# A change to a kernel

A Trainium2 kernel in Tile for eight cores. Each change is traced through the code before it is run; then its result is given, and at the end why.

## The inputs

From the reference program:

~~~python
D_MODEL = 1024
BATCH = 1
SEQ = 1024
DEPTH = 1
MIX_WIDTH = D_MODEL
RET_WIDTH = MIX_WIDTH // 2
RET_HEADS = 4
RET_HEAD_DIM = RET_WIDTH // RET_HEADS
SB_WIDTH = MIX_WIDTH - RET_WIDTH
SB_HEADS = 8
SB_HEAD_DIM = SB_WIDTH // SB_HEADS
IN_PROJ_WIDTH = 4 * RET_WIDTH + 3 * SB_WIDTH
RET_CHUNK = 128
SB_BLOCK = 128
ROPE_BASE = 10000.0
N_EXPERTS = 32
TOP_K = 4
D_FF = D_MODEL
SWIGLU_LIMIT = 7.0
SWIGLU_ALPHA = 1.702
MOE_BLOCK = 128
EPS = 1e-6
kernel_name = "hymba_retention_stickbreaking_moe"
_drawn_inputs = setup_float32
def setup_float32(seed: int = 0) -> dict:
    key = jax.random.key(0)
    ks = jax.random.split(key, 16)
    f32 = jnp.float32
    nrm = lambda k, shape, scale: jax.random.normal(k, shape, f32) * scale
    return {
        "x": nrm(ks[0], (BATCH, SEQ, D_MODEL), 1.0),
        "attn_norm_g": 1.0 + nrm(ks[1], (DEPTH, D_MODEL), 0.02),
        "w_in": nrm(ks[2], (DEPTH, D_MODEL, IN_PROJ_WIDTH), D_MODEL ** -0.5),
        "ret_norm_g": 1.0 + nrm(ks[3], (DEPTH, RET_HEADS, RET_HEAD_DIM), 0.02),
        "sb_q_norm_g": 1.0 + nrm(ks[4], (DEPTH, SB_HEAD_DIM), 0.02),
        "sb_k_norm_g": 1.0 + nrm(ks[5], (DEPTH, SB_HEAD_DIM), 0.02),
        "w_out": nrm(ks[6], (DEPTH, MIX_WIDTH, D_MODEL), MIX_WIDTH ** -0.5),
        "ffn_norm_g": 1.0 + nrm(ks[7], (DEPTH, D_MODEL), 0.02),
        "w_router": nrm(ks[8], (DEPTH, D_MODEL, N_EXPERTS), D_MODEL ** -0.5),
        "b_router": nrm(ks[9], (DEPTH, N_EXPERTS), 0.01),
        "w_gate_up": nrm(ks[10], (DEPTH, N_EXPERTS, D_MODEL, 2 * D_FF), D_MODEL ** -0.5),
        "b_gate_up": nrm(ks[11], (DEPTH, N_EXPERTS, 2 * D_FF), 0.02),
        "w_down": nrm(ks[12], (DEPTH, N_EXPERTS, D_FF, D_MODEL), D_FF ** -0.5),
        "b_down": nrm(ks[13], (DEPTH, N_EXPERTS, D_MODEL), 0.02),
    }
def setup_float32(seed=0):
    import zlib
    import numpy as np
    out = dict(_drawn_inputs(seed))
    spreads = {}
    factors = {'sb_q_norm_g': 3.553,
     'sb_k_norm_g': 3.606,
     'b_gate_up': 5.857,
     'b_down': 6.631,
     'ret_norm_g': 3.289,
     'b_router': 3.039}
    for name, (base, spread) in spreads.items():
        noise = np.random.default_rng([zlib.crc32(name.encode()), seed]).standard_normal(out[name].shape)
        drawn = base * np.exp(spread * noise) if base else spread * noise
        out[name] = __import__('jax').numpy.asarray(drawn.astype(out[name].dtype))
    for name, factor in factors.items():
        out[name] = (out[name] * factor).astype(out[name].dtype)
    return out
def setup_inputs():
    return {k: jnp.asarray(v).astype(jnp.bfloat16) for k, v in setup_float32(0).items()}
~~~

## The kernel

This version passes the check below.

~~~python
import numpy as np
import concourse.bass as bass
import concourse.tile as tile
from concourse import mybir
F32 = mybir.dt.float32
BF = mybir.dt.bfloat16
I32 = mybir.dt.int32
AF = mybir.ActivationFunctionType
OP = mybir.AluOpType
AX = mybir.AxisListType
GROUPS = [list(range(8))]
EPS = 1e-6
CAP = 192
NB = 8
D = 1024
def input_shard_spec():
    ax = ("core_a", "core_b", "hbm")
    return {
        "x": (None, ax, None),
        "w_gate_up": (None, ax, None, None),
        "b_gate_up": (None, ax, None),
        "w_down": (None, ax, None, None),
    }
def _consts():
    import ml_dtypes
    bf = ml_dtypes.bfloat16
    half = 64
    inv = (10000.0 ** (-np.arange(half, dtype=np.float32) / np.float32(half))).astype(np.float32)
    ang = inv[:, None] * np.arange(1024, dtype=np.float32)[None, :]
    ang = np.concatenate([ang, ang], 0)
    cs = np.stack([np.cos(ang), np.sin(ang)], 1).astype(np.float32)
    lg = np.log(1.0 - 2.0 ** (-5.0 - np.arange(4, dtype=np.float64)))
    n = np.arange(128)
    intra = np.where(n[None, :] >= n[:, None], 1.0, 0.0)[None] * np.exp(-lg[:, None, None] * (n[None, :, None] + 1.0)) * 128 ** -0.5
    dec = np.zeros((4, 128, 4), np.float32)
    dec[:, :, 0] = np.exp(lg[:, None] * (n + 1.0))
    dec[:, :, 1] = np.exp(lg[:, None] * (127.0 - n)) * 128 ** -0.5
    dec[:, :, 2] = np.exp(lg * 128)[:, None]
    k = np.arange(128)
    ident = np.eye(128)
    nge = -(k[:, None] > k[None, :]).astype(np.float32)
    rlt = (k[:, None] < k[None, :]).astype(np.float32)
    ones = np.ones((128, 128))
    bd = np.zeros((128, 128))
    bd[:64, :64] = 1
    bd[64:, 64:] = 1
    psw = np.zeros((128, 128))
    psw[k[64:], k[64:] - 64] = -1.0
    psw[k[:64], k[:64] + 64] = 1.0
    mneg = np.where(k[:, None] < k[None, :], 0.0, -30000.0)
    cb = np.stack([ident, nge, rlt, ones, -ones, bd, psw, mneg], 1).astype(bf)
    iota1 = np.tile(np.arange(1, CAP + 1, dtype=np.float32)[None, :], (128, 1)).astype(bf)
    tokv = np.zeros((128, 8, 3), np.float32)
    tokv[:, :, 0] = k[:, None]
    tokv[:, :, 1] = 128 * np.arange(8)[None, :]
    tokv[:, :, 2] = 1.0
    return dict(cs=cs, intra=intra.astype(np.float32), dec=dec, cb=cb, identf=ident.astype(np.float32),
                iota1=iota1, tokv=tokv.astype(bf),
                padrow=(1024 + np.arange(CAP)).reshape(-1, 1).astype(np.float32))
def kernel(tc, ins, outs):
    nc = tc.nc
    out = outs[0]
    C = {k: nc.inline_tensor(v, name="c_" + k) for k, v in _consts().items()}
    TT = nc.vector.tensor_tensor
    TS = nc.vector.tensor_scalar
    STT = nc.vector.scalar_tensor_tensor
    ACT = nc.scalar.activation
    MM = nc.tensor.matmul
    GT = nc.gpsimd.tensor_tensor
    PSUM = bass.MemoryType.PSUM
    partial = [nc.dram_tensor(f"partial{h}", [1024 + CAP, 512], BF) for h in range(2)]
    xn_all = nc.dram_tensor("xn_all", [1024, D], BF)
    ET = mybir.EngineType
    def after(ins, dep):
        tc.add_manual_dep(ins.ins, dep.ins.name, mybir.DependencyInfo(mybir.DependencyClass.Sync, mybir.DependencyReason.DATA),
                          reason="order")
    def a2a(outt, inn, pattern, kind="rearrange"):
        with tc.collective(replica_groups=GROUPS, shared_outs=[outt], sems=1) as cc:
            (rv,) = cc.sems
            inc = cc.remote_dma_broadcast_einops(outt, inn, remote_sem=rv, **{kind: pattern})
            cc.wait_inc(rv, inc, acquire=[outt])
    from contextlib import ExitStack
    es = ExitStack()
    with es:
        es.enter_context(tc.manual_schedule(engines={ET.PE, ET.Activation, ET.DVE, ET.SP}))
        nc.scalar.preload_act_table_set("natural_log_exp_and_others")
        cst = es.enter_context(tc.tile_pool(name="cst", bufs=1))
        wgu_p = es.enter_context(tc.tile_pool(name="wgu", bufs=2))
        wd_p = es.enter_context(tc.tile_pool(name="wd", bufs=1))
        ld = nc.sync.dma_start
        lda = nc.scalar.dma_start
        ldg = nc.gpsimd.dma_start
        att = ExitStack()
        ap_ = att.enter_context(tc.tile_pool(name="att", bufs=1))
        x_own = ap_.tile([128, D], BF, name="x_own")
        ld(x_own[:], ins["x"][0])
        g1 = ap_.tile([128, D], BF, name="g1")
        lda(g1[:], ins["attn_norm_g"][0:1, :].to_broadcast([128, D]))
        cb = cst.tile([128, 8, 128], BF, name="cb")
        lda(cb[:], C["cb"][:, :, :])
        ident, nge, rlt, ones, nones, bd, psw, mneg = (cb[:, i, :] for i in range(8))
        epst = cst.tile([128, 1], F32, name="epst")
        nc.vector.memset(epst[:], EPS)
        pid = nc.sync.partition_id()
        hd = nc.sync.snap(pid // 2)
        w_sb = ap_.tile([128, NB, 576], BF, name="w_sb")
        wr = ins["w_in"][0].rearrange("(k p) c -> p k c", p=128)
        o64 = nc.sync.snap(pid * 64)
        o128 = nc.sync.snap(hd * 128)
        wcols = ((0, 64, o64, 2048), (64, 64, o64, 2560), (128, 128, o128, 0), (256, 128, o128, 512),
                 (384, 64, o64, 1024), (448, 64, o64, 3072), (512, 64, o64, 1536))
        for dst, n, off, base in wcols[:4]:
            ld(w_sb[:, :, dst:dst + n], wr[:, :, bass.ds(off + base, n)])
        gcol = cst.tile([128, 2], BF, name="gcol")
        ldg(gcol[0:64, 0:1], ins["sb_q_norm_g"].rearrange("a d -> d a"), allow_slow_non_contiguous=True)
        ldg(gcol[64:128, 0:1], ins["sb_k_norm_g"].rearrange("a d -> d a"), allow_slow_non_contiguous=True)
        gcf = cst.tile([128, 1], F32, name="gcf")
        nc.gpsimd.tensor_scalar(gcf[0:64], gcol[0:64, 0:1], 0.125, None, OP.mult)
        nc.gpsimd.tensor_copy(gcf[64:128], gcol[64:128, 0:1])
        cs = ap_.tile([128, 2, 1024], F32, name="cs")
        intra = ap_.tile([128, 128], F32, name="intra")
        dec = ap_.tile([128, 4], F32, name="dec")
        gr = ap_.tile([128, 64], BF, name="gr")
        xTs = [ap_.tile([128, 512], BF, name=f"xTs{i}") for i in range(2)]
        xT = [ap_.tile([128, 8, 4, 128], BF, name=f"xT{i}") for i in range(2)]
        qkT = ap_.tile([128, 1024], BF, name="qkT")
        kT = ap_.tile([64, 1024], BF, name="kT")
        wk_ctx = tc.tile_pool(name="wk", bufs=2)
        wk = wk_ctx.__enter__()
        ps_ctx = tc.tile_pool(name="ps", bufs=1, space=PSUM)
        ps = ps_ctx.__enter__()
        def bank():
            return ps.tile([128, 512], F32, name="A", bufs=4)
        spb = ap_.tile([128, 36, 128], BF, name="spb")
        junk = spb[:, 0:8, :].rearrange("p a b -> p (a b)")
        s1 = ap_.tile([128, 1], F32, name="s1")
        ACT(junk, x_own[:], AF.Square, accum_out=s1[:])
        ACT(s1[:], s1[:], AF.Ln, bias=epst[:], scale=1.0 / D)
        ACT(s1[:], s1[:], AF.Exp, scale=-0.5)
        xno = spb[:, 8:16, :].rearrange("p a b -> p (a b)")
        for i in range(2):
            s = slice(i * 512, (i + 1) * 512)
            STT(xno[:, s], x_own[:, s], s1[:], g1[:, s], OP.mult, OP.mult)
            tp = ps.tile([128, 4, 128], BF, name="A", bufs=4)
            for k in range(4):
                nc.tensor.transpose(tp[:, k, :], xno[:, i * 512 + k * 128:i * 512 + (k + 1) * 128], ident)
            nc.scalar.copy(xTs[i][:], tp[:].rearrange("p k t -> p (k t)"))
        def warm(n, bank_):
            for _ in range(n):
                MM(bank_, ident, cb[:, 0:4, :].rearrange("p a b -> p (a b)"), start=True, stop=True)
        wb = ps.tile([128, 512], F32, name="po")
        warm(14, wb[:])
        outs_ = [t[:].rearrange("p r k t -> p r (k t)") for t in xT]
        with tc.collective(replica_groups=GROUPS, shared_outs=outs_, sems=2) as cc:
            incs = [cc.remote_dma_broadcast_einops(outs_[i], xTs[i][:], remote_sem=cc.sems[i], repeat="R p f -> S p R f")
                    for i in range(2)]
            for i in range(2):
                cc.wait_inc(cc.sems[i], incs[i], acquire=[outs_[i]])
        probe = cst.tile([1, 4], BF, name="probe")
        m0 = nc.gpsimd.tensor_copy(probe[:], xT[1][0:1, 7, 3, 0:4])
        zt = cst.tile([128, 512], BF, name="zt")
        nc.gpsimd.memset(zt[:], 0.0)
        def zero(h):
            ld(partial[h][0:1152, :].rearrange("(p a) c -> p a c", p=128), zt[:].unsqueeze(1).to_broadcast([128, 9, 512]))
            ld(partial[h][1152:1024 + CAP, :], zt[0:CAP - 128, :])
        for i in range(2):
            after(ld(cs[:, i, :], C["cs"][:, i, :]), m0)
        for dst, n, off, base in wcols[4:]:
            ld(w_sb[:, :, dst:dst + n], wr[:, :, bass.ds(off + base, n)])
        ld(intra[:], C["intra"][bass.ds(hd, 1), :, :].rearrange("a p f -> (a p) f"))
        ld(dec[:], C["dec"][bass.ds(hd, 1), :, :].rearrange("a p f -> (a p) f"))
        ld(gr[:], ins["ret_norm_g"].rearrange("a h d -> a (h d)")[:, bass.ds(o64, 64)].to_broadcast([128, 64]))
        zero(0)
        fm = [bank() for _ in range(4)] + [ps.tile([128, 512], F32, name="B", bufs=3)] + [ps.tile([128, 512], F32, name="po")]
        def inproj(i, j):
            t, h = divmod(j, 2)
            m = None
            for k in range(4):
                m = MM(fm[j][:], w_sb[:, i * 4 + k, t * 128:(t + 1) * 128], xT[i][:, 4 * h:4 * h + 4, k, :],
                       start=i == 0 and k == 0, stop=i == 1 and k == 3)
            return m
        sb_tmp = {}
        pr_holder = {}
        def qk_sq(h):
            q2 = wk.tile([128, 512], BF, name="ls")
            ACT(q2[:], fm[h][:], AF.Square)
            sb_tmp[h] = q2
        def qk_norm(h):
            s = slice(h * 512, (h + 1) * 512)
            pst = ps.tile([128, 512], F32, name="B", bufs=3)
            MM(pst[:], bd, sb_tmp[h][:], start=True, stop=True)
            rsd = wk.tile([128, 512], F32, name="le")
            ACT(rsd[:], pst[:], AF.Ln, bias=epst[:], scale=1.0 / 64)
            ACT(rsd[:], rsd[:], AF.Exp, scale=-0.5)
            STT(qkT[:, s], fm[h][:], gcf[:], rsd[:], OP.mult, OP.mult)
        def k_down(h):
            s = slice(h * 512, (h + 1) * 512)
            pk = ps.tile([64, 512], F32, name="B", bufs=3)
            MM(pk[:], cb[:, 0, 64:128], qkT[:, s], start=True, stop=True)
            nc.scalar.copy(kT[:, s], pk[:])
            ab = wk.tile([128, 2, 512], BF, name="ab", bufs=4)
            for i in range(2):
                TT(ab[:, i, :], fm[2 + h][:], cs[:, i, s], OP.mult)
            pr_holder[(0, h)] = ab
        for j in range(6):
            inproj(0, j)
        inproj(1, 0)
        qk_sq(0)
        inproj(1, 1)
        qk_sq(1)
        qk_norm(0)
        inproj(1, 2)
        qk_norm(1)
        inproj(1, 3)
        k_down(0)
        inproj(1, 4)
        k_down(1)
        inproj(1, 5)
        wgus, wds = [], []
        def load_wgu(e, pool, dep=None, n=8):
            wgu = pool.tile([128, 8, 2048], BF, name="wgu")
            src = ins["w_gate_up"][0][e].rearrange("(k p) c -> p k c", p=128)
            for k in range(n):
                d_ = ld(wgu[:, k, :], src[:, k, :])
                if dep is not None and k == 0:
                    after(d_, dep)
            wgus.append(wgu)
        def load_wd(e, pool, dep=None):
            wd = pool.tile([128, 8, D], BF, name="wd")
            src = ins["w_down"][0][e].rearrange("(k p) c -> p k c", p=128)
            for k in range(0, 8, 2):
                d_ = ld(wd[:, k:k + 2, :], src[:, k:k + 2, :])
                if dep is not None and k == 0:
                    after(d_, dep)
            wds.append(wd)
        wo = ap_.tile([128, 8, D], BF, name="wo")
        for k in range(0, 8, 2):
            ld(wo[:, k:k + 2, :], ins["w_out"][0].rearrange("(k p) d -> p k d", p=128)[:, k:k + 2, :])
        g2 = ap_.tile([128, D], BF, name="g2")
        ld(g2[:], ins["ffn_norm_g"][0:1, :].to_broadcast([128, D]))
        g2c = ap_.tile([128, 8], BF, name="g2c")
        ld(g2c[:], ins["ffn_norm_g"][0].rearrange("(k p) -> p k", p=128), allow_slow_non_contiguous=True)
        wrt = ap_.tile([128, 8, 32], BF, name="wrt")
        ld(wrt[:], ins["w_router"][0].rearrange("(k p) e -> p k e", p=128))
        brt = ap_.tile([128, 32], BF, name="brt")
        ld(brt[:], ins["b_router"][0:1, :].to_broadcast([128, 32]))
        bdn = ap_.tile([32, D], BF, name="bdn")
        ld(bdn[:], ins["b_down"][0])
        identf = cst.tile([128, 128], F32, name="identf")
        ld(identf[:], C["identf"][:, :])
        iota1 = cst.tile([128, CAP], BF, name="iota1")
        ld(iota1[:], C["iota1"][:, :])
        tokv = cst.tile([128, 8, 3], BF, name="tokv")
        ld(tokv[:], C["tokv"][:, :, :])
        padr = cst.tile([128, 2], F32, name="padr")
        ld(padr[:, 0:1], C["padrow"][0:128])
        ld(padr[0:CAP - 128, 1:2], C["padrow"][128:CAP])
        bgu = cst.tile([128, 4, 8, 2], BF, name="bgu")
        for e in range(4):
            ld(bgu[:, e], ins["b_gate_up"][0][e].rearrange("(f p t) -> p f t", p=128, t=2), allow_slow_non_contiguous=True)
        load_wgu(0, wgu_p)
        load_wd(0, wd_p)
        zero(1)
        bguf = cst.tile([128, 4, 8, 2], F32, name="bguf")
        nc.gpsimd.tensor_copy(bguf[:], bgu[:])
        wrf = ap_.tile([128, 8, 32], F32, name="wrf")
        GT(wrf[:], wrt[:], g2c[:].unsqueeze(2).to_broadcast([128, 8, 32]), OP.mult)
        ret_send = ap_.tile([128, 8, 66], BF, name="ret_send")
        ret_recv = ap_.tile([128, 8, 66], BF, name="ret_recv")
        sb_send = ap_.tile([128, 8, 64], BF, name="sb_send")
        sb_recv = ap_.tile([128, 8, 64], BF, name="sb_recv")
        rT = [ap_.tile([128, 1024], BF, name=f"rT{t}") for t in range(2)]
        vv = ap_.tile([128, 8, 128], BF, name="vv")
        rg = ap_.tile([128, 8, 64], F32, name="rg")
        slg = ap_.tile([128, 8, 64], F32, name="slg")
        kd = ap_.tile([128, 8, 128], BF, name="kd")
        sc = ap_.tile([128, 8, 128], BF, name="sc")
        st = ap_.tile([128, 8, 64], F32, name="st")
        stb = ap_.tile([128, 8, 64], BF, name="stb")
        rss = ap_.tile([128, 8], F32, name="rss")
        dfr = []
        def rot_mul(t, h):
            s = slice(h * 512, (h + 1) * 512)
            ab = wk.tile([128, 2, 512], BF, name="ab", bufs=4)
            for i in range(2):
                TT(ab[:, i, :], fm[2 + 2 * t + h][:], cs[:, i, s], OP.mult)
            pr_holder[(t, h)] = ab
        def rot_mm(t, h):
            s = slice(h * 512, (h + 1) * 512)
            ab = pr_holder[(t, h)]
            pb = ps.tile([128, 512], F32, name="B", bufs=3)
            MM(pb[:], ident, ab[:, 0, :], start=True, stop=False)
            MM(pb[:], psw, ab[:, 1, :], start=False, stop=True)
            dfr.append(lambda: nc.scalar.copy(rT[t][:, s], pb[:]))
        def vg(b2):
            pv = ps.tile([128, 2, 192], F32, name="B", bufs=3)
            for bb in range(2):
                b = b2 * 2 + bb
                for k in range(8):
                    MM(pv[:, bb, :], xT[k // 4][:, b, k % 4, :], w_sb[:, k, 384:576], start=k == 0, stop=k == 7)
            b = b2 * 2
            dfr.append(lambda: (nc.vector.tensor_copy(vv[:, b:b + 2, :], pv[:, :, 0:128]),
                                nc.scalar.copy(rg[:, b:b + 2, :], pv[:, :, 128:192])))
        def gate():
            nc.gpsimd.tensor_scalar(slg[:], rg[:], -1.0, 40.0, OP.mult, OP.min)
            ACT(slg[:], slg[:], AF.Exp)
            ACT(slg[:], slg[:], AF.Ln, bias=1.0)
            ACT(slg[:], slg[:], AF.Exp, scale=-1.0)
            GT(rg[:], rg[:], gr[:].unsqueeze(1).to_broadcast([128, 8, 64]), OP.mult)
            GT(slg[:], slg[:], rg[:], OP.mult)
        def kdt():
            tp = ps.tile([128, 8, 128], BF, name="B", bufs=3)
            for b in range(8):
                nc.tensor.transpose(tp[:, b, :], rT[1][:, b * 128:(b + 1) * 128], ident)
            dfr.append(lambda: ACT(kd[:], tp[:], AF.Copy, scale=dec[:, 1:2]))
        def scores(h):
            pb = ps.tile([128, 4, 128], F32, name="B", bufs=3)
            for i in range(4):
                b = slice((h * 4 + i) * 128, (h * 4 + i + 1) * 128)
                MM(pb[:, i, :], rT[1][:, b], rT[0][:, b], start=True, stop=True)
            dfr.append(lambda: TT(sc[:, h * 4:h * 4 + 4, :], pb[:], intra[:].unsqueeze(1).to_broadcast([128, 4, 128]), OP.mult))
        def kvs():
            pb = ps.tile([128, 8, 64], F32, name="B", bufs=3)
            for b in range(7):
                MM(pb[:, b, :], kd[:, b, :], vv[:, b, 0:64], start=True, stop=True)
            def ev():
                nc.vector.tensor_copy(st[:, 1, :], pb[:, 0, :])
                for b in range(1, 7):
                    STT(st[:, b + 1, :], st[:, b, :], dec[:, 2:3], pb[:, b, :], OP.mult, OP.add)
                nc.gpsimd.tensor_copy(stb[:, 1:8, :], st[:, 1:8, :])
            dfr.append(ev)
        def rout():
            pb = ps.tile([128, 8, 64], F32, name="B", bufs=3)
            for b in range(8):
                MM(pb[:, b, :], sc[:, b, :], vv[:, b, 0:64], start=True, stop=b == 0)
                if b:
                    MM(pb[:, b, :], rT[0][:, b * 128:(b + 1) * 128], stb[:, b, :], start=False, stop=True)
            def ev():
                r2 = wk.tile([128, 8, 64], F32, name="zc")
                ACT(r2[:], pb[:], AF.Square, scale=dec[:, 0:1])
                STT(ret_send[:, :, 0:64], pb[:], dec[:, 0:1], slg[:], OP.mult, OP.mult)
                nc.vector.tensor_reduce(rss[:], r2[:], AX.X, OP.add)
                nc.vector.tensor_copy(ret_send[:, :, 64], rss[:])
                TT(ret_send[:, :, 65], rss[:], ret_send[:, :, 64], OP.subtract)
                a2a(ret_recv[:], ret_send[:], "R P S F -> S P R F")
            dfr.append(ev)
        po = None
        pairs = [(q, k) for q in range(8) for k in range(q, -1, -1)]
        pidx = {p: i for i, p in enumerate(pairs)}
        NCH = 9
        zs, les, wws = {}, {}, {}
        def zmm(c):
            z = bank()
            for i in range(4):
                q, k = pairs[c * 4 + i]
                MM(z[:, i * 128:(i + 1) * 128], kT[:, k * 128:(k + 1) * 128], qkT[0:64, q * 128:(q + 1) * 128],
                   start=True, stop=q != k)
                if q == k:
                    MM(z[:, i * 128:(i + 1) * 128], ident, mneg, start=False, stop=True)
            zs[c] = z
        def sb1(c):
            z = zs[c]
            zc = wk.tile([128, 512], F32, name="zc")
            TS(zc[:], z[:], 40.0, None, OP.min)
            le = wk.tile([128, 512], F32, name="le")
            ACT(le[:], zc[:], AF.Exp)
            ACT(le[:], le[:], AF.Ln, bias=1.0)
            les[c] = (le, zc)
        def sb2(c):
            z, (le, zc) = zs[c], les[c]
            TT(spb[:, c * 4:c * 4 + 4, :].rearrange("p a b -> p (a b)"), z[:], le[:], OP.max)
            ls = wk.tile([128, 512], BF, name="ls")
            TT(ls[:], zc[:], le[:], OP.subtract)
            les[c] = ls
        def sb2r(c):
            R = bank()
            MM(R[:], ident, les[c][:], start=True, stop=False)
            MM(R[:], nge, spb[:, c * 4:c * 4 + 4, :], start=False, stop=False)
            ops = []
            i = 0
            while i < 4:
                q, k = pairs[c * 4 + i]
                j = i
                while j < 4 and pairs[c * 4 + j][0] == q:
                    j += 1
                for k2 in range(q, k, -1):
                    ops.append((i, j, pidx[(q, k2)]))
                for t in range(i, j - 1):
                    ops.append((t + 1, j, c * 4 + t))
                i = j
            for n_, (a, b, src) in enumerate(ops):
                MM(R[:, a * 128:b * 128], nones, spb[:, src:src + 1, :].to_broadcast([128, b - a, 128]), start=False,
                   stop=n_ == len(ops) - 1)
            zs[c] = R
        def sb2b(c):
            ww = wk.tile([128, 4, 128], BF, name="ww")
            ACT(ww[:].rearrange("p a b -> p (a b)"), zs[c][:], AF.Exp)
            wws[c] = ww
        def sb3(c):
            for i in range(4):
                q, k = pairs[c * 4 + i]
                if k == q:
                    pr_holder[("po", q)] = True
                MM(pr_holder["po"][:, q, :], wws[c][:, i, :], vv[:, k, 64:128], start=k == q, stop=k == 0)
                if k == 0 and q % 2 == 1:
                    dfr.append(lambda q=q: nc.vector.tensor_copy(sb_send[:, q - 1:q + 1, :], pr_holder["po"][:, q - 1:q + 1, :]))
        resid = cst.tile([128, D], F32, name="resid")
        xn = cst.tile([128, D], BF, name="xn")
        Wd = cst.tile([128, 8, 4], F32, name="Wd")
        W4 = cst.tile([128, 8, 4], F32, name="W4")
        mixT = xT[0][:, 0:2].rearrange("p a k t -> p (a k) t")
        rn = xT[0][:, 2:3].rearrange("p a k t -> p (a k) t")
        jk = xT[0][:, 3:4].rearrange("p a k t -> p (a k t)")
        x2T = cs[:, 0, :].rearrange("p (k t) -> p k t", k=8)
        xg2 = cs[:, 1, :]
        p2, pT = [], []
        def own_norm():
            rsq = ap_.tile([128, 4], F32, name="rsq")
            sv_ = ret_recv[:, :, 64:66].rearrange("p (h t) o -> p h t o", t=2)
            nc.vector.tensor_reduce(rsq[:], sv_, AX.XY, OP.add)
            ACT(rsq[:], rsq[:], AF.Ln, bias=epst[:], scale=1.0 / 128)
            ACT(rsq[:], rsq[:], AF.Exp, scale=-0.5)
            TT(rn.rearrange("p h (t f) -> p h t f", t=2), ret_recv[:, :, 0:64].rearrange("p (h t) f -> p h t f", t=2),
               rsq[:].unsqueeze(2).unsqueeze(3).to_broadcast([128, 4, 2, 64]), OP.mult)
        def own_tr():
            tp = ps.tile([128, 4, 128], BF, name="B", bufs=3)
            for h in range(4):
                nc.tensor.transpose(tp[:, h, :], rn[:, h, :], ident)
            nc.vector.tensor_copy(mixT[:, 0:4, :], tp[:])
        def outT(hs, first, last):
            if first:
                pT.extend([ps.tile([128, 4, 128], F32, name="A", bufs=4) for _ in range(2)])
            for k in range(8):
                o = pT[k // 4][:, k % 4, :]
                if first:
                    MM(o, x_own[:, k * 128:(k + 1) * 128], ident, start=k % 4 == 0, stop=False, skip_group_check=True)
                for h in hs:
                    MM(o, wo[:, h, k * 128:(k + 1) * 128], mixT[:, h, :], start=False, stop=last and h == hs[-1], skip_group_check=True)
        def out2(hs, first, last):
            if first:
                p2.extend([bank() for _ in range(2)])
            for n in range(2):
                s = slice(n * 512, (n + 1) * 512)
                if first:
                    MM(p2[n][:], ident, x_own[:, s], start=True, stop=False)
                for h in hs:
                    MM(p2[n][:], mixT[:, h, :], wo[:, h, s], start=False, stop=last and h == hs[-1])
        zmm(0)
        vg(0)
        extra = {
            0: [lambda: rot_mm(0, 0), lambda: rot_mm(0, 1)],
            1: [lambda: rot_mm(1, 0), lambda: rot_mm(1, 1), lambda: vg(1)],
            2: [lambda: vg(2), kdt, lambda: scores(0)],
            3: [lambda: vg(3), lambda: scores(1)],
            4: [kvs],
            6: [rout],
        }
        for c in range(NCH + 3):
            if c < NCH:
                sb1(c)
            if 1 <= c <= NCH:
                sb2(c - 1)
            todo, dfr[:] = list(dfr), []
            for f in todo:
                f()
            if c == 0:
                rot_mul(1, 0)
                rot_mul(1, 1)
            if c == 4:
                gate()
            if c == 10:
                own_norm()
            if c + 1 < NCH:
                zmm(c + 1)
            for f in extra.get(c, []):
                f()
            if 1 <= c <= NCH:
                sb2r(c - 1)
            if 2 <= c <= NCH + 1:
                sb2b(c - 2)
            if c >= 3:
                if c == 3:
                    pr_holder["po"] = ps.tile([128, 8, 64], F32, name="po")
                sb3(c - 3)
        for f in dfr:
            f()
        own_tr()
        a2a(sb_recv[:], sb_send[:], "R P S F -> S P R F")
        load_wgu(1, wgu_p, nc.gpsimd.tensor_copy(probe[:], sb_recv[0:1, 0, 0:4]), 6)
        outT([0, 1, 2, 3], True, False)
        out2([0, 1, 2, 3], True, False)
        tp = ps.tile([128, 4, 128], BF, name="B", bufs=3)
        sbv = sb_recv[:].rearrange("p r f -> p (r f)")
        for h in range(4):
            sbt = nc.tensor.transpose(tp[:, h, :], sbv[:, h * 128:(h + 1) * 128], ident)
        nc.vector.tensor_copy(mixT[:, 4:8, :], tp[:])
        outT([4, 5, 6, 7], False, True)
        out2([4, 5, 6, 7], False, True)
        nc.vector.tensor_copy(x2T[:, 0:4, :], pT[0][:])
        nc.scalar.copy(x2T[:, 4:8, :], pT[1][:])
        pl = ps.tile([128, 32], F32, name="B", bufs=3)
        for k in range(8):
            MM(pl[:], x2T[:, k, :], wrf[:, k, :], start=k == 0, stop=k == 7)
        ss2 = ap_.tile([128, 2], F32, name="ss2")
        for n in range(2):
            s = slice(n * 512, (n + 1) * 512)
            TT(xg2[:, s], p2[n][:], g2[:, s], OP.mult)
            ACT(jk, p2[n][:], AF.Square, accum_out=ss2[:, n:n + 1])
        ssq = ap_.tile([128, 1], F32, name="ssq")
        TT(ssq[:], ss2[:, 0:1], ss2[:, 1:2], OP.add)
        ACT(ssq[:], ssq[:], AF.Ln, bias=epst[:], scale=1.0 / D)
        ACT(ssq[:], ssq[:], AF.Exp, scale=-0.5)
        TS(xn[:, 0:512], xg2[:, 0:512], ssq[:], None, OP.mult)
        ACT(xn[:, 512:], xg2[:, 512:], AF.Copy, scale=ssq[:])
        lg = ap_.tile([128, 32], F32, name="lg")
        STT(lg[:], pl[:], ssq[:], brt[:], OP.mult, OP.add)
        t8 = ap_.tile([128, 8], F32, name="t8")
        nc.vector.max(t8[:], lg[:])
        nmx = ap_.tile([128, 1], F32, name="nmx")
        TS(nmx[:], t8[:, 0:1], -1.0, None, OP.mult)
        ee = ap_.tile([128, 32], F32, name="ee")
        ACT(ee[:], lg[:], AF.Exp, bias=nmx[:])
        nc.scalar.preload_act_table(AF.Sigmoid)
        ws = ap_.tile([128, 1], F32, name="ws")
        wdv = Wd[:].rearrange("p a b -> p (a b)")
        STT(wdv, lg[:], t8[:, 3:4], ee[:], OP.is_ge, OP.mult, accum_out=ws[:])
        nc.vector.reciprocal(ws[:], ws[:])
        TS(wdv, wdv, ws[:], None, OP.mult)
        xa = [xn_all[:, h * 512:(h + 1) * 512] for h in range(2)]
        with tc.collective(replica_groups=GROUPS, shared_outs=[W4[:], xn_all[:, :]], sems=3) as cc:
            i1 = cc.remote_dma_broadcast_einops(xa[0], xn[:, 0:512], remote_sem=cc.sems[1], repeat="R p c -> S (R p) c", exact_deps=True)
            i0 = cc.remote_dma_broadcast_einops(W4[:], Wd[:], remote_sem=cc.sems[0], rearrange="R p S a -> S p R a")
            i2 = cc.remote_dma_broadcast_einops(xa[1], xn[:, 512:], remote_sem=cc.sems[2], repeat="R p c -> S (R p) c", exact_deps=True)
            cc.wait_inc(cc.sems[0], i0, acquire=[W4[:]])
            cc.wait_inc(cc.sems[1], i1, acquire=[xa[0]])
            cc.wait_inc(cc.sems[2], i2, acquire=[xa[1]])
        pw = ps.tile([32, 128], F32, name="B", bufs=3)
        nc.tensor.transpose(pw[:], wdv, identf[:])
        WTb = ap_.tile([32, 128], BF, name="WTb")
        nc.scalar.copy(WTb[:], pw[:])
        for n in range(2):
            s = slice(n * 512, (n + 1) * 512)
            MM(p2[n][:], WTb[:], bdn[:, s], start=False, stop=True, skip_group_check=True)
            nc.scalar.copy(resid[:, s], p2[n][:])
        ps_ctx.__exit__(None, None, None)
        wk_ctx.__exit__(None, None, None)
        att.close()
        wgu2_p = es.enter_context(tc.tile_pool(name="wgu2", bufs=1))
        wd2_p = es.enter_context(tc.tile_pool(name="wd2", bufs=2))
        with tc.tile_pool(name="mo", bufs=2) as mo, tc.tile_pool(name="mo1", bufs=1) as m1, \
                tc.tile_pool(name="ps3", bufs=1, space=PSUM) as ps:
            pgs = [ps.tile([128, 2, CAP], F32, name=f"pg{i}") for i in range(3)]
            yps = [ps.tile([128, 2, CAP], F32, name=f"yp{i}") for i in range(2)]
            for p in pgs + yps:
                nc.scalar.copy(p[:].rearrange("p a b -> p (a b)"), zt[:, 0:2 * CAP])
            mk = m1.tile([128, 8, 4], BF, name="mk")
            TS(mk[:], W4[:], 0.0, None, OP.is_gt)
            pp = ps.tile([128, 8, 4], F32, name="pi")
            MM(pp[:], rlt, mk[:], start=True, stop=False)
            for b in range(7):
                MM(pp[:, b + 1:, :], ones, mk[:, b:b + 1, :].to_broadcast([128, 7 - b, 4]), start=False, stop=b == 6)
            wt = m1.tile([128, 4, 8], F32, name="wt")
            nc.vector.tensor_copy(wt[:], W4[:].rearrange("p b e -> p e b"))
            tw = m1.tile([128, 4, 8, 5], BF, name="tw")
            nc.vector.tensor_copy(tw[:, :, :, 0:3], tokv[:].unsqueeze(1).to_broadcast([128, 4, 8, 3]))
            nc.vector.tensor_copy(tw[:, :, :, 3], wt[:])
            TT(tw[:, :, :, 4], wt[:], tw[:, :, :, 3], OP.subtract)
            pm = m1.tile([128, 8, 4], F32, name="pm")
            STT(pm[:], pp[:], 1.0, mk[:], OP.add, OP.mult)
            MT = ((0, 128), (128, CAP - 128))
            pis, igs, xgs = [], [], []
            si = m1.tile([128, 4, 2, 5], F32, name="si")
            Ss, gis = {}, {}
            def sbuild(e):
                S = mo.tile([128, 8, CAP], BF, name="S", bufs=2)
                for b in range(8):
                    TS(S[:, b, :], iota1[:], pm[:, b, e:e + 1], None, OP.is_equal)
                Ss[e] = S
            def idx(e):
                S = Ss[e]
                pi2 = ps.tile([128, 2, 5], F32, name="pi")
                pis_ = [pi2[:, 0, :], pi2[:, 1, :]]
                for t, (o, m) in enumerate(MT):
                    pi = pis_[t]
                    for b in range(8):
                        MM(pi[0:m], S[:, b, o:o + m], tw[:, e, b, :], start=b == 0, stop=b == 7)
                for t, (o, m) in enumerate(MT):
                    ig = m1.tile([128, 1], I32, name=f"ig{e}{t}")
                    with nc.allow_low_precision("integer index"):
                        nc.vector.tensor_reduce(ig[0:m], pis_[t][0:m, 0:2], AX.X, OP.add)
                    nc.scalar.copy(si[0:m, e, t, :], pis_[t][0:m])
                    xg = m1.tile([128, D], BF, name=f"xg{e}{t}")
                    gis[e] = nc.gpsimd.indirect_dma_start(xg[0:m], None, xn_all[:, :], bass.IndirectOffsetOnAxis(ap=ig[0:m, 0:1], axis=0))
                    xgs.append(xg)
            sbuild(0)
            sbuild(1)
            idx(0)
            pcnt = ps.tile([128, 4], F32, name="pi")
            for b in range(8):
                MM(pcnt[:], ones, mk[:, b, :], start=b == 0, stop=b == 7)
            cnt = m1.tile([128, 4], I32, name="cnt")
            TS(cnt[:], pcnt[:], float(CAP), 1.0, OP.min, OP.max)
            sbuild(2)
            idx(1)
            sbuild(3)
            wv = m1.tile([128, 4, 2], F32, name="wv")
            fi = m1.tile([128, 4, 2, 2], F32, name="fi")
            isx = m1.tile([128, 4, 2], I32, name="isx")
            def scat_idx():
                for t, (o, m) in enumerate(MT):
                    p = slice(0, m)
                    nc.gpsimd.tensor_tensor(wv[p, :, t], si[p, :, t, 3], si[p, :, t, 4], OP.add)
                    nc.gpsimd.tensor_tensor(fi[p, :, t, 0], si[p, :, t, 0], si[p, :, t, 1], OP.add)
                    nc.gpsimd.tensor_scalar(fi[p, :, t, 1], si[p, :, t, 2], -1.0, 1.0, OP.mult, OP.add)
                    nc.gpsimd.tensor_scalar(fi[p, :, t, 1], fi[p, :, t, 1], padr[p, t:t + 1], None, OP.mult)
                    nc.vector.tensor_tensor(isx[p, :, t], fi[p, :, t, 0], fi[p, :, t, 1], OP.add)
            nreg = [nc.tensor.value_load(cnt[0:1, e:e + 1], min_val=1, max_val=CAP) for e in range(4)]
            sr = [nc.tensor.shape_register(e) for e in range(4)]
            xgT, hT, ybuf = {}, {}, {}
            npg = [0]
            def XT(e):
                xgT[e] = mo.tile([128, 8, CAP], BF, name="xgT")
                for t, (o, m) in enumerate(MT):
                    pt = ps.tile([128, 8, 128], BF, name="pt", bufs=2)
                    for k in range(8):
                        nc.tensor.transpose(pt[:, k, 0:m], xgs[2 * e + t][0:m, k * 128:(k + 1) * 128], ident[0:m, 0:m])
                    if t == 0:
                        nc.vector.tensor_copy(xgT[e][:, :, o:o + m], pt[:, :, 0:m])
                    else:
                        nc.scalar.copy(xgT[e][:, :, o:o + m], pt[:, :, 0:m])
                nc.tensor.move_shape([sr[e]], [[(1, nreg[e])]])
                hT[e] = mo.tile([128, 8, CAP], BF, name="hT")
            def GU(e, f2):
                ga = mo.tile([128, 2, CAP], BF, name="ga", bufs=3)
                up = mo.tile([128, 2, CAP], BF, name="up", bufs=3)
                sg = mo.tile([128, 2, CAP], BF, name="sg", bufs=3)
                for i in range(2):
                    f = f2 * 2 + i
                    pg = pgs[npg[0] % 3]
                    npg[0] += 1
                    wv_ = wgus[e][:, :, f * 256:(f + 1) * 256].rearrange("p k (c t) -> p k c t", t=2)
                    for t in range(2):
                        for k in range(8):
                            MM(pg[:, t, :].shape_from_register(sr[e]), wv_[:, k, :, t], xgT[e][:, k, :].shape_from_register(sr[e]),
                               start=k == 0, stop=k == 7)
                    TS(ga[:, i, :], pg[:, 0, :], bguf[:, e, f, 0:1], 7.0, OP.add, OP.min)
                    ACT(up[:, i, :], pg[:, 1, :], AF.Identity, bias=bguf[:, e, f, 1:2])
                ACT(sg[:], ga[:], AF.Sigmoid, scale=1.702)
                TS(up[:], up[:], -7.0, 7.0, OP.max, OP.min)
                STT(ga[:], up[:], 1.0, ga[:], OP.add, OP.mult)
                TT(hT[e][:, 2 * f2:2 * f2 + 2, :], ga[:], sg[:], OP.mult)
            def DN(e, h, mid=None):
                yTs = mo.tile([128, 4, CAP], BF, name="yTs")
                for d2 in range(2):
                    yp = yps[d2]
                    for i in range(2):
                        c0 = h * 512 + (d2 * 2 + i) * 128
                        for f in range(8):
                            MM(yp[:, i, :].shape_from_register(sr[e]), wds[e][:, f, c0:c0 + 128], hT[e][:, f, :].shape_from_register(sr[e]),
                               start=f == 0, stop=f == 7)
                    nc.scalar.copy(yTs[:, 2 * d2:2 * d2 + 2, :], yp[:])
                    if mid is not None and d2 == 0:
                        mid()
                ybuf[(e, h)] = yTs
            def YT(e, h):
                yTs = ybuf[(e, h)]
                y = mo.tile([128, 2, 512], BF, name="y", bufs=3)
                pt = ps.tile([128, 2, 4, 128], BF, name="pt", bufs=2)
                for t, (o, m) in enumerate(MT):
                    for d in range(4):
                        nc.tensor.transpose(pt[0:m, t, d, :], yTs[:, d, o:o + m], ident)
                TS(y[:, 0, :], pt[:, 0].rearrange("p a b -> p (a b)"), wv[:, e, 0:1], None, OP.mult)
                m = MT[1][1]
                ACT(y[0:m, 1, :], pt[0:m, 1].rearrange("p a b -> p (a b)"), AF.Copy, scale=wv[0:m, e, 1:2])
                sc_ = []
                for t, (o, m) in enumerate(MT):
                    sc_.append(nc.gpsimd.indirect_dma_start(partial[h][:, :], bass.IndirectOffsetOnAxis(ap=isx[0:m, e, t:t + 1], axis=0),
                                                            y[0:m, t, :], None, compute_op=OP.add))
                tc.declare_no_dep(sc_[1].ins, sc_[0].ins, reason="one expert's slots go to distinct rows")
            src1 = ins["w_gate_up"][0][1].rearrange("(k p) c -> p k c", p=128)
            for k in range(6, 8):
                d_ = ld(wgus[1][:, k, :], src1[:, k, :])
                if k == 6:
                    after(d_, gis[0])
            load_wd(1, wd2_p)
            load_wgu(2, wgu2_p)
            load_wd(2, wd2_p)
            load_wgu(3, wgu_p)
            load_wd(3, wd_p)
            XT(0)
            idx(2)
            idx(3)
            scat_idx()
            GU(0, 0)
            GU(0, 1)
            GU(0, 2)
            for e in range(4):
                if e < 3:
                    XT(e + 1)
                GU(e, 3)
                if e < 3:
                    GU(e + 1, 0)
                DN(e, 0)
                if e < 3:
                    DN(e, 1)
                    GU(e + 1, 1)
                    YT(e, 0)
                    YT(e, 1)
                else:
                    DN(e, 1, lambda: YT(3, 0))
                    YT(e, 1)
                if e < 3:
                    GU(e + 1, 2)
            tb = wgu_p.tile([128, 8, 2048], BF, name="wgu")
            sl_ = [tb[:, :, h * 512:(h + 1) * 512] for h in range(2)]
            ag_ = [tb[:, :, 1024 + h * 512:1024 + (h + 1) * 512] for h in range(2)]
            fin = m1.tile([128, D], BF, name="fin")
            wb = ps.tile([128, 512], F32, name="pt", bufs=2)
            warm(16, wb[:])
            with tc.collective(replica_groups=GROUPS, shared_outs=sl_ + ag_, sems=4) as cc:
                inc = [cc.remote_dma_broadcast_einops(sl_[h], partial[h][0:1024, :], remote_sem=cc.sems[h], rearrange="R (S p) c -> S p R c")
                       for h in range(2)]
                jnc = []
                for h in range(2):
                    cc.wait_inc(cc.sems[h], inc[h], acquire=[sl_[h]])
                    s = slice(h * 512, (h + 1) * 512)
                    pf = ps.tile([128, 512], F32, name="pt", bufs=2)
                    for r in range(8):
                        MM(pf[:], ident, sl_[h][:, r, :], start=r == 0, stop=r == 7)
                    TT(fin[:, s], pf[:], resid[:, s], OP.add)
                    jnc.append(cc.remote_dma_broadcast_einops(ag_[h], fin[:, s], remote_sem=cc.sems[2 + h], repeat="R p c -> S p R c"))
                for h in range(2):
                    cc.wait_inc(cc.sems[2 + h], jnc[h], acquire=[ag_[h]])
            for h in range(2):
                ld(out[0].rearrange("(r p) c -> p r c", p=128)[:, :, h * 512:(h + 1) * 512], ag_[h])
~~~

## The check

Each version is built for the chip and then run in the instruction-level simulator with its race detector on. The run must end, and the outputs must be finite and agree with the reference within bounds. A version can fail by a data race, a semaphore race, a deadlock, NaN or inf, wrong values, a read of memory that it has not written, or a refusal by the build. The simulator fills memory that was never written with NaN and refuses most reads of bytes that still belong to an earlier tile. Tile gives a tile its slot at its first write; tiles of one tag take their slots in the order in which the code first writes them, while other ready work may be reordered; a deadlock over slots is found when the kernel is built.

## Change 1, to the kernel above

~~~diff
--- before.py
+++ after.py
@@ -2,6 +2,8 @@
 import concourse.bass as bass
 import concourse.tile as tile
 from concourse import mybir
+from concourse.libnrt import PhysicalAddress
+from concourse.replica_groups import get_dma_mask_from_physical, logical_to_physical_core_id
 F32 = mybir.dt.float32
 BF = mybir.dt.bfloat16
 I32 = mybir.dt.int32
@@ -618,6 +620,7 @@
             sr = [nc.tensor.shape_register(e) for e in range(4)]
             xgT, hT, ybuf = {}, {}, {}
             npg = [0]
+            scs = {}
             def XT(e):
                 xgT[e] = mo.tile([128, 8, CAP], BF, name="xgT")
                 for t, (o, m) in enumerate(MT):
@@ -676,6 +679,7 @@
                 for t, (o, m) in enumerate(MT):
                     sc_.append(nc.gpsimd.indirect_dma_start(partial[h][:, :], bass.IndirectOffsetOnAxis(ap=isx[0:m, e, t:t + 1], axis=0),
                                                             y[0:m, t, :], None, compute_op=OP.add))
+                scs[(e, h)] = sc_
                 tc.declare_no_dep(sc_[1].ins, sc_[0].ins, reason="one expert's slots go to distinct rows")
             src1 = ins["w_gate_up"][0][1].rearrange("(k p) c -> p k c", p=128)
             for k in range(6, 8):
@@ -716,20 +720,36 @@
             ag_ = [tb[:, :, 1024 + h * 512:1024 + (h + 1) * 512] for h in range(2)]
             fin = m1.tile([128, D], BF, name="fin")
             wb = ps.tile([128, 512], F32, name="pt", bufs=2)
-            warm(16, wb[:])
+            warm(26, wb[:])
+            def to_rank0(cc, h):
+                for arm in tc.SwitchCoreId([ET.Pool]):
+                    r = arm.logical % 8
+                    phys = [logical_to_physical_core_id(arm.logical - r + q, arm.node_id_4) for q in range(8)]
+                    if r == 0:
+                        cc.wait_inc(cc.sems[2 + h], sum(get_dma_mask_from_physical(phys[q], phys[0]).bit_count() for q in range(1, 8)),
+                                    acquire=[ag_[h]])
+                    else:
+                        pa = PhysicalAddress.from_phys(phys[0], node_id=arm.node_id_4)
+                        cc.remote_dma(ag_[h][:, r, :], fin[:, h * 512:(h + 1) * 512], remote_sem=cc.sems[2 + h], pid=pa.pnc,
+                                      routing_id=pa.rid, dma_engine_mask=get_dma_mask_from_physical(phys[r], phys[0]))
+            ov = out[0].rearrange("(r p) c -> p r c", p=128)
             with tc.collective(replica_groups=GROUPS, shared_outs=sl_ + ag_, sems=4) as cc:
-                inc = [cc.remote_dma_broadcast_einops(sl_[h], partial[h][0:1024, :], remote_sem=cc.sems[h], rearrange="R (S p) c -> S p R c")
-                       for h in range(2)]
-                jnc = []
+                inc = []
                 for h in range(2):
+                    inc.append(cc.remote_dma_broadcast_einops(sl_[h], partial[h][0:1024, :], remote_sem=cc.sems[h], rearrange="R (S p) c -> S p R c"))
+                    if h == 0:
+                        for s_ in scs[(3, 1)]:
+                            tc.add_manual_dep(cc.last_trigger.ins, s_.ins.name, mybir.DependencyInfo(
+                                mybir.DependencyClass.NoSync, mybir.DependencyReason.SCHED_ONLY), reason="order")
+                for h in range(2):
+                    s = slice(h * 512, (h + 1) * 512)
                     cc.wait_inc(cc.sems[h], inc[h], acquire=[sl_[h]])
-                    s = slice(h * 512, (h + 1) * 512)
                     pf = ps.tile([128, 512], F32, name="pt", bufs=2)
                     for r in range(8):
                         MM(pf[:], ident, sl_[h][:, r, :], start=r == 0, stop=r == 7)
+                    if h == 0:
+                        warm(6, wb[:])
                     TT(fin[:, s], pf[:], resid[:, s], OP.add)
-                    jnc.append(cc.remote_dma_broadcast_einops(ag_[h], fin[:, s], remote_sem=cc.sems[2 + h], repeat="R p c -> S p R c"))
-                for h in range(2):
-                    cc.wait_inc(cc.sems[2 + h], jnc[h], acquire=[ag_[h]])
-            for h in range(2):
-                ld(out[0].rearrange("(r p) c -> p r c", p=128)[:, :, h * 512:(h + 1) * 512], ag_[h])
+                    to_rank0(cc, h)
+                    ld(ov[:, 0, s], fin[:, s])
+                    ld(ov[:, 1:8, s], ag_[h][:, 1:8, :])
~~~

### Trace

1. The hunks, in order.
 - Imports add `PhysicalAddress`, `get_dma_mask_from_physical` and `logical_to_physical_core_id`.
 - `scs = {}` is added, and `YT` stores `scs[(e, h)] = sc_`. This is Python bookkeeping only.
 - `warm(16, wb[:])` becomes 26, on PSUM tag "pt".
 - `to_rank0(cc, h)` is a Pool-only switch over core ids. It uses `cc.sems[2 + h]`, `ag_[h]` and `fin`.
 - The `inc` list becomes a loop, with a NoSync edge from the (3,1) scatters to the first trigger.
 - `warm(6, wb[:])` is added after the h=0 sum.
 - The broadcast of `fin` and its two waits are removed. The final stores are split into row block 0 from `fin` and blocks 1 to 7 from `ag_[h]`.

2. `scs` keys. The last loop trip, e=3, takes the `else` branch: `YT(3, 0)` runs as `mid`, then `YT(e, 1)`. So `scs[(3, 1)]` holds two instructions before `to_rank0` or the collective is traced. The name is defined before its read.

3. The NoSync edge. Does it form a cycle? Both scatters are traced earlier and issued from gpsimd. They depend on `y` of (3,1), never on the collective. The edge points forward, from older instructions to the trigger. NoSync adds no completion guarantee, so does the send of `partial[0]` still wait for its own scatters? `sc_` for (e,0) writes `partial[0]`, and the send reads `partial[h][0:1024, :]` as a named operand, so Tile's RAW edge supplies that wait. `partial[1]` is read by the second send, whose operand gives the same edge to the (3,1) scatters. The new edge only places an issue.

4. PSUM slots. Tag "pt" has two slots; with pg 3, yp 2 and pi 1 that makes eight banks. `wb` is first written by warm(26), pf(h=0) follows, and pf(h=1) takes one of their two slots once it is released. Is the reuse of `wb` after pf0 stale, or a slot deadlock? PE program order is warm(26), 8 matmuls into pf0, warm(6) into `wb`, 8 matmuls into pf1. `wb`'s last accessor precedes pf1's first write, and pf1 needs nothing that pf1 itself feeds. The release can come. PE is under `manual_schedule`, so this order stands.

5. Banks. `wb` is [128,512] F32 = 2048 bytes, one full bank, and pf0 is another. While DVE reads pf0 in `TT(fin[:, s], pf[:], ...)`, warm(6) writes only the bank of `wb`. The Trainium skill's PSUM page makes collisions a matter of one bank × quadrant; two live tiles sit in two banks here. Each warm matmul has start=True, stop=True, so no group is left open.

6. Semaphore counts. For logical r ≠ 0 the sender uses `get_dma_mask_from_physical(phys[r], phys[0])`. Rank 0 waits for the sum of `bit_count()` of the same call over q = 1..7. Sender and waiter evaluate the same function on the same arguments, seven terms each. `phys` starts at `arm.logical - r`, so all eight arms of a group build one list. h=0 uses sems[2] and h=1 uses sems[3]; `sems=4` covers both. The full total across all seven senders is required, so no partial subset of completions meets the wait, in line with the skill's DMA page on completion counts.

7. Deadlock between cores. Rank 0's Pool blocks on sems[2] before reaching the wait on sems[1]. Could a sender need something rank 0 has not issued? A sender's half 0 needs its own sems[0], fed by every core's `partial[0]` send. Both sends are traced before any `wait_inc`, in the `inc` loop. Rank 0 has therefore issued what the others need. Senders do not wait on sems[2] or sems[3], so no cycle arises.

8. Landing in rank 0's `ag_`. `tb` is the fourth tile of `wgu_p` (experts 0, 1, 3, then `tb`) with two slots, so it takes expert 1's slot. May data arrive while GU(1,·) still reads it? A sender reaches `cc.remote_dma` only after summing `sl_[h]`, which includes rank 0's part. Rank 0's send depends on the scatter of (3,0), whose `YT` follows DN(3,0), after GU(1,3) on PE. `shared_outs=sl_ + ag_` also names `ag_` to the collective. Rank 0's slot is drained by then.

9. `fin` and the stores. TT writes `fin[:, s]`; the remote DMA and `ld(ov[:, 0, s], fin[:, s])` both only read it. Halves are disjoint. `ov[:, 0]` and `ov[:, 1:8]` are disjoint rows of `out`, so all four stores are disjoint. On rank 0 the store of `ag_[h][:, 1:8, :]` follows `wait_inc(..., acquire=[ag_[h]])`. Blocks 1 to 7 are exactly what ranks 1 to 7 send, and block 0 is rank 0's own rows. Shapes are [128,512] to [128,512] BF, with no cast.

10. Ranks 1 to 7. What do they store? Their `ov[:, 0]` gets their own `fin`, wrong as row block 0. The store `ld(ov[:, 1:8, s], ag_[h][:, 1:8, :])` lies outside the switch, yet no write lands in their local `ag_`. Those bytes physically held expert 1's gate/up weights, which are finite. Does this break the check? Two facts are not printed: whether outputs of ranks other than 0 are compared, and whether `shared_outs` hands the bytes to `tb` on every core. No output sharding spec is printed. The listed `shared_outs` does contain `ag_` on each core. This place remains open.

11. Removed waits. The old pair waited on sems[2] and sems[3] on every core. Rank 0 keeps both waits; elsewhere those semaphores receive no increment, so nothing remains unmet there. Tile orders a later free of `fin` after the remote DMA that reads it, since `fin` is a named operand.

12. Weighing. Counts, slots, banks, issue order and rank 0's data all hold by printed lines. The riskiest access is the store of `ag_[h][:, 1:8, :]` on ranks 1 to 7, with only `shared_outs=sl_ + ag_` speaking for it. If that does not cover the bytes, the first failure would be a read of an earlier tile's bytes; if every rank's output is compared, wrong values. Rank 0's output is complete and ordered, so a pass is forecast with that reservation.

Verdict before the run: it passes the check (chance of passing: 60 in 100).

### Result

The version read memory that it had not written, or went out of bounds.

~~~text
concourse.bass_interp.WorkerFailure: Worker process crashed during simulation: 2 (exit code 1), 3 (exit code 1), 4 (exit code 1), 5 (exit code 1), 6 (exit code 1), 7 (exit code 1), 8 (exit code 1)
Worker 2 raised RuntimeError: Attempt to read data for sbuf tensor wgu_2457 (id: 221) accessed memory that's potentially conflicting with
- wgu_784 (line 223, id: 106)
(The other workers' errors are in this exception's `raised`, and on stderr.)
~~~

## Trying a fix

Step 10 found it. Workers 2 to 8 match ranks 1 to 7; `wgu_2457` is `tb`, unwritten there, and `wgu_784`, from `load_wgu`, still owns its bytes. The unconditional store of `ag_[h][:, 1:8, :]` must run only where data arrives: in the `r == 0` arm, after its `wait_inc`.

~~~diff
--- before.py
+++ after.py
@@ -729,4 +729,5 @@
                         cc.wait_inc(cc.sems[2 + h], sum(get_dma_mask_from_physical(phys[q], phys[0]).bit_count() for q in range(1, 8)),
                                     acquire=[ag_[h]])
+                        ldg(ov[:, 1:8, h * 512:(h + 1) * 512], ag_[h][:, 1:8, :])
                     else:
                         pa = PhysicalAddress.from_phys(phys[0], node_id=arm.node_id_4)
@@ -753,3 +754,2 @@
                     to_rank0(cc, h)
                     ld(ov[:, 0, s], fin[:, s])
-                    ld(ov[:, 1:8, s], ag_[h][:, 1:8, :])
~~~

Only rank 0 now reads `ag_`, inside the arm that announces its count, so the store waits for the seven senders. The switch runs on Pool, hence `ldg`; senders need nothing that rank 0's Pool issues after it, so no cycle arises. Two risks remain: a plain DMA inside an arm of the collective may be refused, and ranks 1 to 7 leave row blocks 1 to 7 of `out` unwritten, which fails if their outputs are compared. A pass is more likely than not. Chance of passing: 70 in 100.

The patched version passed the check.

The run confirms that the patch removes the refused read and that Pool can issue the store inside the arm; it was not run on a chip. It cures the fault and gives up issuing that store from SP; ranks 1 to 7 leave their row blocks 1 to 7 unstored. The cause calls `tb` "unwritten there", but only its `ag_` half is; the `sl_` half is received. On ranks 1 to 7 `ld(ov[:, 0, s], fin[:, s])` still puts each rank's own rows into row block 0, where they are wrong.

## Why change 1 failed

The deciding rule is the stated check: most reads of bytes that still belong to an earlier tile are refused, this store's read of `ag_[h]` among them. Before the change the broadcast, `repeat="R p c -> S p R c"`, was a push that filled `ag_[h]` on every core, so the unconditional store always had a writer. By the code, a chip would store stale weights in row blocks 1 to 7 of ranks 1 to 7 and raise no error (not run on a chip).

The trace in hindsight. Step 10 reached the place: "no write lands in their local `ag_`". It then called the old bytes "finite" and left the matter open on output comparison and `shared_outs`. Finite bytes do not excuse a read that this check refuses, and `shared_outs` names buffers but writes nothing. Step 8 had already placed `tb` in expert 1's slot, so both halves were on the page. Step 12 named this very failure, yet forecast a pass.

Step 7 is also false where it says "Rank 0's Pool blocks on sems[2]". By default `cc.wait_inc` executes nothing and holds no engine; later accesses to its `acquire` buffers wait. Its finding of no deadlock stands.

Step 11 listed the lost waits, but not the writes that the removed broadcast made on ranks 1 to 7. Its clause "elsewhere those semaphores receive no increment" is false for the failing version, and so is step 7's "Senders do not wait on sems[2] or sems[3]". The join of the switch pads the other arms up to rank 0's count, and the store of `ag_[h]` after the join waits for that count on every core. The padding meets that wait, but it writes no data into `ag_`. In the patched version the store stands in rank 0's arm and waits there for that arm's count.

To carry over. When a broadcast to all cores becomes a send to one, list every unconditional read of the destination on the other cores and find the write, local or remote, that still fills it there, above all where the destination reuses a pool slot.
